# A change to a kernel

A Trainium2 kernel in raw Bass. Each change is traced through the code before it is run; then its result is given, and at the end why.

## The inputs

From the reference program:

~~~python
D_MODEL = 2048
BATCH = 1
SEQ = 256
DEPTH = 1
MEM_LEN = 256
EPS = 1e-6
D_FF = 5504
MLA_HEADS = 8
MLA_NOPE = 128
MLA_ROPE = 64
MLA_QK = MLA_NOPE + MLA_ROPE
MLA_V = 128
MLA_Q_RANK = 512
MLA_KV_RANK = 256
ROPE_BASE = 10000.0
Q_BLOCK = 128
HG_HEADS = 8
HG_DK = 128
HG_DV = 128
HG_CHUNK = 64
MLA_WIDTH = MLA_HEADS * MLA_V
HG_WIDTH = HG_HEADS * HG_DV
MIX_WIDTH = MLA_WIDTH + HG_WIDTH
HG_KW = HG_HEADS * HG_DK
IN_SIZES = (MLA_Q_RANK, MLA_KV_RANK, MLA_ROPE, HG_KW, HG_KW, HG_WIDTH, HG_WIDTH)
IN_COLS = int(sum(IN_SIZES))
IN_SPLITS = [int(v) for v in np.cumsum(IN_SIZES)[:-1]]
MEM_HEADS = 4
MEM_HD = 128
MEM_WIDTH = MEM_HEADS * MEM_HD
kernel_name = "hymba_mla_hgrn2_macaron_layer"
~~~

The reference program's inputs, by name, type and shape:

~~~text
x: float32 [1, 256, 2048]
mem: float32 [1, 256, 2048]
positions: int32 [1, 256]
ffn1_norm: float32 [1, 2048]
ffn1_w_gate: float32 [1, 2048, 5504]
ffn1_w_up: float32 [1, 2048, 5504]
ffn1_w_down: float32 [1, 5504, 2048]
mix_norm: float32 [1, 2048]
w_in: float32 [1, 2048, 4928]
mla_q_a_norm: float32 [1, 512]
mla_w_q_up: float32 [1, 512, 1536]
mla_kv_a_norm: float32 [1, 256]
mla_w_kv_up: float32 [1, 256, 2048]
mla_q_norm: float32 [1, 192]
mla_k_norm: float32 [1, 192]
mla_out_norm: float32 [1, 1024]
hg_lb_logits: float32 [2, 1024]
hg_out_norm: float32 [1, 128]
w_out: float32 [1, 2048, 2048]
xattn_norm: float32 [1, 2048]
mem_norm: float32 [1, 2048]
xattn_w_q: float32 [1, 2048, 512]
xattn_w_kv: float32 [1, 2048, 1024]
xattn_q_norm: float32 [1, 128]
xattn_k_norm: float32 [1, 128]
xattn_w_o: float32 [1, 512, 2048]
ffn2_norm: float32 [1, 2048]
ffn2_w_gate: float32 [1, 2048, 5504]
ffn2_w_up: float32 [1, 2048, 5504]
ffn2_w_down: float32 [1, 5504, 2048]
~~~

## The kernel

This version passes the check below. Parts that the changes do not touch are left out, as marked.

~~~python
from contextlib import ExitStack
from dataclasses import dataclass, field
import numpy as np
import concourse.bass as bass
from concourse import mybir
F32 = mybir.dt.float32
F32R = mybir.dt.float32r
I32 = mybir.dt.int32
U8 = mybir.dt.uint8
ALU = mybir.AluOpType
ACT = mybir.ActivationFunctionType
AX = mybir.AxisListType.X
# ... lines 13 to 47 left out
RAW_PARTS = ((0, 1), (2, 4))
MADE_PARTS = ((0, 2), (2, 4))
@dataclass
class Duo:
    f: int
    up: bool
    half: int
    block: int
    width: int
    order: str
    units: list
    plains: list
    ready: tuple = ()
    raws: list = field(default_factory=list)
    firsts: list = field(default_factory=list)
    seconds: list = field(default_factory=list)
    def steps(self):
        return [(kind, self.order[:i].count(kind)) for i, kind in enumerate(self.order)]
    def parts_at(self):
        left = self.order[self.order.rindex("u"):].count("p")
        return ("p", len(self.plains) - left + 1) if left > 1 else ("second", 0)
    def place(self, c):
        for kind, n in self.steps():
            if kind == "u":
                self.raws.append(c)
                c += 2
            else:
                self.firsts.append(c)
                c += 1
        for n in range(len(self.plains)):
            self.seconds.append(c)
            c += 1
        self.end = c
        return c
def over(ap, n):
    return ap.unsqueeze(2).broadcast_to([ap.shape[0], ap.shape[1], n])
def under(ap, n):
    return ap.unsqueeze(1).broadcast_to([ap.shape[0], n, ap.shape[1]])
def uppers(ap, level):
    return ap.rearrange("p (n u m) -> p n u m", u=2, m=2 ** (level - 1))[:, :, 1, :]
def layer(nc, a, out):
    SEQ, D = a["x"].shape[1:]
    MEM = a["mem"].shape[1]
    FF = a["ffn1_w_gate"].shape[2]
    TT, MT = SEQ // P, MEM // P
    KD, DB = D // P, D // NW
    FT, FA = FF // P, 24
    HALVES = ((0, FA), (FA, FT - FA))
    ROPE = 2 * RH
    QR = a["mla_q_a_norm"].shape[1] // P
    KR = a["mla_kv_a_norm"].shape[1] // P
    QK = a["mla_q_norm"].shape[1]
    AH = a["mla_w_q_up"].shape[2] // QK
    HG = a["hg_lb_logits"].shape[1] // P
    HH = HG // 2
    XH = a["xattn_w_o"].shape[1] // P
    SCALE, X_SCALE = float(QK) ** -0.5, float(P) ** -0.5
    ctx = ExitStack()
    with ctx:
        def sb(name, shape, dt=F32):
            return ctx.enter_context(nc.sbuf_tensor(name, shape, dt))
        def sem(name):
            return ctx.enter_context(nc.semaphore(name))
        x = sb("x_res", [P, TT, D])
        w_hi = sb("w_hi", [P, SPLIT, 4 * NW], F32R)
        stage = sb("stage", [P, 2 * TT, NW])
        gate, nat = stage[:, 0:TT, :], stage[:, TT:2 * TT, :]
        ident = sb("ident", [P, P])
        gains = sb("gains", [P, 116])
        one = sb("one", [P, 1])
        cs = sb("cos_sin", [P, 2, TT, RH])
        pe_gain = sb("pe_gain", [P, 2, ROPE])
        bound = sb("bound", [P, 2, HG])
        sums = sb("sums", [P, 82])
        rsq = sb("rsq", [P, 82])
        half = sb("minus_half", [P, 16])
        smax = sb("score_max", [P, 4, 4])
# ... lines 125 to 133 stand in the diff
        sb("ring_fence", [P, (RAW * 8 * KB + ring - nc.sbuf_base) // 4])
        raw = nc.alloc_sbuf_tensor_at("w_raw", [P, RAW, 4 * NW], F32, offset=ring)
        w_lo = nc.alloc_sbuf_tensor_at("w_lo", [P, RAW, 4 * NW], F32R, offset=ring)
        late = -(-nc.sbuf_base // 64) * 64
        sb("late_fence", [P, (2 * KB + late - nc.sbuf_base) // 4])
        level_mask = nc.alloc_sbuf_tensor_at("level_mask", [P, LEVELS, P], U8, offset=late)
        causal = nc.alloc_sbuf_tensor_at("causal", [P, SEQ], F32, offset=late + KB)
        slab_bytes = 106 * KB + 512
        base = -(-nc.sbuf_base // 64) * 64
        sb("slab_fence", [P, (slab_bytes + base - nc.sbuf_base) // 4])
        def at(name, kb, shape, dt=F32):
            n = 4
            for v in shape[1:]:
                n *= v
            assert kb * KB + n <= slab_bytes, name
            return nc.alloc_sbuf_tensor_at(name, shape, dt, offset=base + int(kb * KB))
        hT_hi = at("hT_hi", 0, [P, KD, SEQ], F32R)
        hT_lo = at("hT_lo", 16, [P, KD, SEQ], F32R)
        q_nat = at("q_nat", 0, [P, TT, AH * QK])
        kv_nat = at("kv_nat", 12, [P, TT, AH * 2 * P])
        q_pe = at("q_pe", 28, [P, TT, AH, ROPE])
        probT = at("probT", 0, [P, 2, 6 * P])
        A0 = 32
        actT_hi = at("actT_hi", A0, [P, FA, SEQ], F32R)
        actT_lo = at("actT_lo", A0 + 24, [P, FA, SEQ], F32R)
        xT = at("xT_raw", A0, [P, KD, SEQ])
        mem_nat = at("mem_nat", A0 + 32, [P, MT, D])
        pos_i = at("pos_i", A0 + 52, [P, TT], I32)
        pos_f = at("pos_f", A0 + 52.0625, [P, TT])
        freq = at("freq", A0 + 52.125, [P, RH])
        ang = at("ang", A0 + 52.5, [P, 2, TT * RH])
        turns = at("turns", A0 + 53, [P, 2, TT * RH])
        rest = at("rest", A0 + 53.5, [P, 2, TT * RH])
        lbt = at("lbt", A0 + 54, [P, 6, HG])
        mask_i = at("mask_i", A0 + 48, [P, LEVELS, P], I32)
        bT = at("bT", A0, [P, 4, SEQ])
        kxT = at("kxT", A0 + 4, [P, 4, SEQ])
        qxT = at("qxT", A0 + 8, [P, 4, SEQ])
        lfT = at("lfT", A0 + 12, [P, 4, SEQ])
        wave = at("wave", A0 + 16, [P, 2, 4 * SEQ])
        AT = at("AT", A0 + 24, [P, HG, 3, P])
        V = at("V", A0 + 36, [P, TT, HG * P])
        G = at("G", A0 + 44, [P, TT, HG * P])
        cqT_hi = at("cqT_hi", A0 + 52, [P, QR, SEQ], F32R)
        cqT_lo = at("cqT_lo", A0 + 56, [P, QR, SEQ], F32R)
        ckvT_hi = at("ckvT_hi", A0 + 60, [P, KR, SEQ], F32R)
        ckvT_lo = at("ckvT_lo", A0 + 62, [P, KR, SEQ], F32R)
        ckv_nat = at("ckv_nat", A0 + 64, [P, TT, KR * P + ROPE])
        o_hg = at("o_hg", A0 + 66.5, [P, TT, HG * P])
        qTn = at("qTn", A0, [P, AH, SEQ])
        kTn = at("kTn", A0 + 8, [P, AH, SEQ])
        qTp = [at("qTp_even", A0 + 16, [P, AH // 2, SEQ]), at("qTp_odd", 6, [P, AH // 2, SEQ])]
        kTp = at("kTp", A0 + 20, [P, AH // 2, SEQ])
        k_pe = at("k_pe", A0 + 56, [P, TT, AH, ROPE])
        q_tmp = at("q_tmp", A0 + 12, [P, 2, AH, ROPE])
        k_tmp = at("k_tmp", A0 + 66.5, [P, 2, ROPE])
        k_sq = at("k_sq", A0 + 67.5, [P, TT, ROPE])
        job = {place: at("job_" + place, A0 + kb, [P, 4 * NW]) for place, kb in (("A", 66.5), ("C", 56), ("V", 36), ("G", 44))}
        o_mla = at("o_mla", A0 + 56, [P, TT, AH * P])
        catT_hi = at("catT_hi", A0 + 24, [P, 16, SEQ], F32R)
        catT_lo = at("catT_lo", A0 + 40, [P, 16, SEQ], F32R)
        mT_hi = at("mT_hi", A0, [P, KD, MEM], F32R)
        memT = at("memT_raw", A0 + 56, [P, KD, MEM])
        mT_lo = at("mT_lo", A0 + 56, [P, KD, MEM], F32R)
        memkT = at("memkT", A0 + 16, [P, XH, MEM])
        memv = at("memv", A0 + 20, [P, MT, XH * P])
        xqT = at("xqT", A0 + 24, [P, XH, SEQ])
        x_probT = at("x_probT", A0 + 28, [P, 2, TT, 4 * P])
        xo = at("xo", A0 + 36, [P, TT, XH * P])
        xoT_hi = at("xoT_hi", A0 + 40, [P, XH, SEQ], F32R)
        xoT_lo = at("xoT_lo", A0 + 44, [P, XH, SEQ], F32R)
        hS_hi, hS_lo, hS_sum, aS_hi, aS_los, aS_sums = {}, {}, {}, {}, {}, {}
        for f, hs_lo, as_hi, as_lo in ((1, 54, 60, 67.5), (2, 56, 64, 70)):
            nh, na = H_SUMS[f], max(A_SUMS[f])
            hS_hi[f] = at(f"hS_hi_{f}", A0 + 48, [P, nh, 4, P], F32R)
            hS_lo[f] = at(f"hS_lo_{f}", A0 + hs_lo, [P, nh, 4, P], F32R)
            hS_sum[f] = at(f"hS_sum_{f}", A0 + hs_lo, [P, nh, 4, P])
            aS_hi[f] = at(f"aS_hi_{f}", A0 + as_hi, [P, na, 3, P], F32R)
            aS_los[f] = [at(f"aS_lo{n}_{f}", A0 + as_lo + 1.5 * n, [P, 3, P], F32R) for n in range(na - 1)]
            aS_los[f].append(nc.alloc_sbuf_tensor_at(f"aS_lo{na - 1}_{f}", [P, 3, P], F32R, offset=late))
            aS_sums[f] = [at(f"aS_sum{n}_{f}", A0 + as_lo + 1.5 * n, [P, 3, P]) for n in range(na - 1)]
            aS_sums[f].append(nc.alloc_sbuf_tensor_at(f"aS_sum{na - 1}_{f}", [P, 3, P], F32, offset=late))
        actT_sum = at("actT_sum", A0 + 24, [P, FA, SEQ])
        flat = [at(f"flat_{n}", A0 + kb, [P, 2, SEQ]) for n, kb in enumerate((20, 22, 16, 18))]
        memk_nat = at("memk_nat", A0 + 48, [P, MT, XH * P])
        memk = at("memk", A0 + 52, [P, MT, XH * P])
        acc = ctx.enter_context(nc.psum_tensor("acc", [P, 2, TT, NW], F32))
        tr = ctx.enter_context(nc.psum_tensor("tr", [P, 2, NW], F32))
        small = ctx.enter_context(nc.psum_tensor("small", [P, 2, NW], F32))
        loaded = [sem(f"raw_loaded{s}") for s in range(RAW)]
        hi_done = sem("hi_done")
        lo_done = sem("lo_done")
        slot_used = sem("slot_used")
        acc_taken = [sem("acc_taken0"), sem("acc_taken1")]
        tr_ready = [sem("tr_ready0"), sem("tr_ready1")]
        tr_taken = [sem("tr_taken0"), sem("tr_taken1")]
        t_hi = sem("turned_hi")
        small_ready = [sem("small_ready0"), sem("small_ready1")]
        small_taken = [sem("small_taken0"), sem("small_taken1")]
        dve_done, act_done, pool_done = sem("dve_done"), sem("act_done"), sem("pool_done")
        gains_in, rest_in, ident_in, const_in, x_in, mem_in = sem("gains_in"), sem("rest_of_gains_in"), sem("ident_in"), sem("const_in"), sem("x_in"), sem("mem_in")
        xT_in = [sem(f"xT_in{k}") for k in range(4 + 6)]
        first_in = [sem(f"first_slot_in{k}") for k in range(4 + 1)]
        first_hi, first_lo = sem("first_slot_hi"), sem("first_slot_lo")
        x_hi, x_lo = sem("x_turned_hi"), sem("x_turned_lo")
        memT_in = sem("memT_in")
        m_hi, m_lo = sem("mem_turned_hi"), sem("mem_turned_lo")
        out_done = sem("out_done")
        job_in, job_kept = ({place: sem(f"job_{name}_{place}") for place in job} for name in ("in", "kept"))
        job_made = sem("job_made")
        named = {}
        def ev(name):
            if name not in named:
                named[name] = sem(name)
            return named[name]
        GAIN_ROWS = [("ffn1_norm", KD), ("mem_norm", KD), ("mix_norm", KD), ("xattn_norm", KD), ("ffn2_norm", KD),
                     ("mla_out_norm", AH), ("hg_lb_logits", 2 * HG), ("mla_q_a_norm", QR), ("mla_kv_a_norm", KR),
                     ("xattn_q_norm", 1), ("xattn_k_norm", 1), ("hg_out_norm", 1), ("mla_q_norm", 1), ("mla_k_norm", 1)]
        col, N_ROWS = {}, 0
        for name, n in GAIN_ROWS:
            col[name] = N_ROWS
            N_ROWS += n
        NORMS = {"mem": (MT, D), "x1": (TT, D), "memk": (MT * XH, P), "x2": (TT, D), "cq": (TT, QR * P), "ckv": (TT, KR * P),
                 "q": (TT * AH, QK), "k": (TT * AH, QK), "hg": (TT * HG, P), "o_mla": (TT, AH * P), "x3": (TT, D),
                 "xq": (TT * XH, P), "x4": (TT, D)}
        at_col, c = {}, 0
        for name, (n, _) in NORMS.items():
            at_col[name] = c
            c += n
        KPE = c
        def cols(t, name, i=0, n=None):
            c = at_col[name] + i
            return t[:, c:c + (NORMS[name][0] if n is None else n)]
        slots, blocks, groups, splits, fills = {}, {}, {}, {}, {}
        count = {}
        def number(table, name, n=1):
            table[name] = count.get(id(table), 0)
            count[id(table)] = table[name] + n
        DUOS, FIRST, LAST, NAMES = [], {}, {}, {1: "x1", 2: "x4"}
        def number_ffn(f):
            number(slots, (f, "up", 0), 8)
            number(blocks, (f, "up", 0), 2)
            FIRST[f] = len(DUOS)
            for h, (f0, tiles) in enumerate(HALVES):
# ... lines 278 to 284 stand in the diff
                                                          if (f, h) == (1, 0) else
                                                          ("upupupup", [0, 2, 4, 6], [(8, 4), (12, 4), (16, 4), (20, 4)])
                                                          if h == 0 else
                                                          ("upupupp", [0, 2, 4], [(6, 4), (10, 3), (13, 3), (16, 3)]))))
            LAST[f] = len(DUOS) - 1
            c = slots[f, "up", 0] + 8
            for duo in DUOS[FIRST[f]:]:
                number(slots, (f, duo.up, duo.half, duo.block), duo.place(c) - c)
                c = duo.end
        MIX = ["hf0", "hq0", "cq", "ckv", "hi0", "hf1", "hq1", "hg0", "hi1", "hg1"]
        STEPS = LEVELS + 1
        STEP0 = {0: 11, 1: 31}
        number_ffn(1)
        number(groups, "x_in", DB)
        number(splits, "x_in", DB)
        number(slots, "mix", 4 * len(MIX))
        number(blocks, "mix", len(MIX))
        for n in ("hf0", "hq0", "cq", "ckv", "hf1", "hq1"):
            number(groups, n)
        for n in ("cq", "ckv"):
            number(splits, n)
        number(slots, "q_up", 3)
        number(blocks, "q_up", 3)
        number(slots, "kv_up", 2)
        number(blocks, "kv_up", 4)
        number(fills, "steps", 2 * STEPS)
        number(fills, "av", 2)
        for n, parts in (("cat_hg", 2), ("qn", 2), ("qp", 1), ("kn", 2), ("kp", 1)):
            number(groups, n, parts)
        number(splits, "cat_hg", 2)
        number(fills, "mla", 2 * (AH // 2))
        number(groups, "prob", AH // 2)
        for n in ("w_out_hg", "w_out"):
            number(slots, n, 2 * DB)
            number(blocks, n, DB)
        number(groups, "cat_mla", 2)
        number(splits, "cat_mla", 2)
        number(groups, "x_out", DB)
        number(splits, "x_out", DB)
        number(slots, "mem_k", 4)
        number(blocks, "mem_k", 1)
        number(slots, "xq", 4)
        number(blocks, "xq", 1)
        number(groups, "memk")
        number(slots, "mem_v", 4)
        number(blocks, "mem_v", 1)
        number(groups, "xq")
        number(fills, "xattn", 2 * (XH // 2))
        number(groups, "x_prob", XH // 2)
        number(groups, "xo")
        number(splits, "xo")
        number(slots, "w_o", DB)
        number(blocks, "w_o", DB)
        number(groups, "x_o", DB)
        number(splits, "x_o", DB)
        number_ffn(2)
        fetches = [1] * DUOS[-1].end
        fetches[0] = 0
        for duo in DUOS:
            for r in duo.raws:
                fetches[r], fetches[r + 1] = 2 if duo.up else 1, 0
            for n in duo.ready:
                fetches[duo.raws[n] + 1] = 1
        M = slots["mix"]
        def landed(c):
            return 16 * sum(fetches[c % RAW:c + 1:RAW])
        GB = {f: blocks[f, "up", 0] % 2 for f in (1, 2)}
        PARTS = [small[:, 0, :], small[:, 1, :], tr[:, 1, :]]
        short = [c for d in DUOS for slots_ in (d.firsts, d.seconds) for c, (_, tiles) in zip(slots_, d.plains) if tiles == 2]
        def freed(c, i):
            return 2 * (c - SPLIT) + (2 if c - SPLIT in short else i + 1)
        def unit_number(m, n):
            return sum(len(d.raws) - len(d.ready) for d in DUOS[:m]) + sum(i not in DUOS[m].ready for i in range(n))
        def job_of(d, n):
            return JOBS.index((d.half, d.block, n))
        def sums_before(f):
            return (f - 1) * (H_SUMS[1] + sum(A_SUMS[1]))
# ... lines 362 to 391 left out
        def _(sp):
# ... lines 393 to 400 left out
            def load_duos(f):
                wg, wu, wd = (a[f"ffn{f}_w_{n}"][0] for n in ("gate", "up", "down"))
                for m in range(FIRST[f], LAST[f] + 1):
# ... lines 404 to 432 left out
                    for kind, n in d.steps():
                        if kind == "u" and n in d.ready:
                            load_ready(d.raws[n], d.units[n], n)
                            continue
                        if kind == "u":
                            load_unit(d.raws[n], d.units[n])
# ... lines 439 to 488 left out
            def job_weights(j):
                h, b, n = JOBS[j]
                place, earlier = JOB_PLACES[j], JOB_PLACES[:j].count(JOB_PLACES[j])
# ... lines 492 to 496 left out
                if place == "A" and JOB_STEPS[j] > 24:
# ... lines 498 to 502 left out
            def job_store(j):
                h, b, n = JOBS[j]
                place, w = JOB_PLACES[j], min(4, HALVES[h][1] - 4 * b) * P
# ... lines 506 to 508 left out
            def jobs_around(m):
                for j, step in enumerate(JOB_STEPS):
                    if m == step + 6:
                        job_store(j)
                for j, step in enumerate(JOB_STEPS):
# ... lines 514 to 540 left out
            for place in sorted(job):
                sp.wait_ge(job_kept[place], 16 * JOB_PLACES.count(place))
# ... lines 543 to 636 left out
        def _(act):
# ... lines 638 to 708 left out
                ins.then_inc(ev("sums_hi"), 1)
            def flat_x():
                for n in range(H_SUMS[2]):
                    act.wait_ge(tr_ready[n % 2], groups["x_o"] + n // 2 + 1)
                    for m in range(2):
                        k = 2 * n + m
                        nc.scalar.activation(flat[n][:, m, :], tr[:, n % 2, m * SEQ:(m + 1) * SEQ], ACT.Copy,
                                             scale=gains[:, col["ffn2_norm"] + k:col["ffn2_norm"] + k + 1])
                    if n == 1:
                        turned_hi(hT_hi, 0, groups["x_o"], 0, gain=col["ffn2_norm"])
                        hi(slots["w_o"] + 3, 0, 4, NW)
            def flat_first():
                for k in range(2 * H_SUMS[1]):
                    ins = nc.scalar.activation(flat[k // 2][:, k % 2, :], xT[:, k, :], ACT.Copy,
                                               scale=gains[:, col["ffn1_norm"] + k:col["ffn1_norm"] + k + 1])
                ins.then_inc(ev("flat_first"), 1)
            def hi_raw(c, width):
                act.wait_ge(loaded[c % RAW], landed(c))
                for i, (k0, k1) in enumerate(RAW_PARTS):
                    act.wait_ge(slot_used, freed(c, i))
                    nc.scalar.activation(piece(w_hi, c % SPLIT, k0, k1, width), piece(raw, c % RAW, k0, k1, width), ACT.Copy).then_inc(hi_done, 1)
            def hi_made(c, n, width):
                if n is None:
                    act.wait_ge(loaded[c % RAW], landed(c))
                for i, (k0, k1) in enumerate(MADE_PARTS):
                    if n is not None:
                        act.wait_ge(ev("combined"), 2 * n + i + 1)
                    act.wait_ge(slot_used, freed(c, i))
                    nc.scalar.activation(piece(w_hi, c % SPLIT, k0, k1, width), piece(raw, c % RAW, k0, k1, width), ACT.Copy).then_inc(hi_done, 1)
            def turn_round_hi(m, r):
                d, (b, tiles) = DUOS[m], turned_block(m)
                n = min(2, tiles - 2 * r)
                act.wait_ge(ev("turn_ready"), 2 * turns_of(m) + r + 1)
                v = 2 * b + r
                if v < A_SUMS[d.f][d.half]:
                    act.wait_ge(ev("sums_made"), sums_number(m, max(0, v - 3)))
                    nc.scalar.activation(flat[v % 4][:].rearrange("p k t -> p (k t)"), tr[:, 0, :], ACT.Copy)
                nc.scalar.activation(actT_hi[:, 4 * b + 2 * r:4 * b + 2 * r + n, :], tr[:, 0, 0:n * SEQ].rearrange("p (k t) -> p k t", k=n),
                                     ACT.Copy).then_inc(ev("turn_hi"), 1)
            def first_part(m, width):
                act.wait_ge(slot_used, 2 * (DUOS[m].raws[-1] + 2))
                if DUOS[m].up and turns_in(DUOS[m]):
                    act.wait_ge(ev("nat_done"), turns_of(m) + 1)
                nc.scalar.activation(gate[:, 0, 0:width], PARTS[0][:, 0:width], ACT.Copy).then_inc(ev("first_part"), 1)
            def duos(f):
                m0 = FIRST[f]
                hi_raw(DUOS[m0].raws[0], NW)
                hi_made(DUOS[m0].raws[0] + 1, unit_number(m0, 0), NW)
                for m in range(m0, LAST[f] + 1):
                    d = DUOS[m]
                    w = d.width
                    for kind, n in d.steps():
                        if f == 1 and m == 1 and (kind, n) == ("u", 1):
                            squares_mem(0)
                        if kind == "u" and n:
                            hi_raw(d.raws[n], w)
                            hi_made(d.raws[n] + 1, None if n in d.ready else unit_number(m, n), w)
                        if kind == "p":
                            hi(d.firsts[n], 0, d.plains[n][1], w)
                        if n == 1 and turns_in(d):
                            turn_round_hi(m, "up".index(kind))
                        if (kind, n) == d.parts_at():
                            first_part(m, w)
                    for n, (k, tiles) in enumerate(d.plains):
                        if d.up and n == 2:
                            for t in range(TT):
                                act.wait_ge(ev("first_taken"), TT * m + t + 1)
                                nc.scalar.activation(gate[:, t, 0:w], gate[:, t, 0:w], ACT.Silu,
                                                     scale=cols(rsq, NAMES[f], t, 1)).then_inc(ev("gated"), 1)
                        hi(d.seconds[n], 0, tiles, w)
                        if ("second", n) == d.parts_at():
                            first_part(m, w)
                        if f == 1 and m == 1 and n == 0:
                            squares_mem(1)
                        if m == LAST[1] and n in (1, 2):
                            turned_hi(hT_hi, 4 * (n - 1), groups["x_in"] + n - 1, 0, gain=col["mix_norm"])
                    if m < LAST[f]:
                        e = DUOS[m + 1]
# ... lines 787 to 793 stand in the diff
                    if f == 1 and s < 4:
                        first_slots(s)
                    elif not (f == 2 and s == 0):
                        hi(c + s, 0, 4, NW)
                    if f == 1 and s == 5:
                        flat_first()
                    if f == 2 and s < 6:
                        entry(name, s)
                if f == 1:
                    act.wait_ge(x_in, 16 * TT)
                    square_sums("x1", x)
                for n in range(H_SUMS[f]):
                    sums_hi(sums_before(f) + n, [(hS_hi[f][:, n], hS_sum[f][:, n])])
                hi(c + 7, 0, 4, NW)
                act.wait_ge(ev("rsq_" + name), 1)
                act.wait_ge(slot_used, 2 * (c + 4))
                for t in range(TT):
                    ins = nc.scalar.activation(gate[:, t, :], acc[:, B % 2, t, :], ACT.Silu, scale=cols(rsq, name, t, 1))
                ins.then_inc(acc_taken[B % 2], 1)
            def first_slots(s):
                for k in range(4):
                    if s == 0:
                        act.wait_ge(xT_in[k], 16)
                        x_turned(k)
                        act.wait_ge(first_in[k], 16)
                        nc.scalar.activation(w_hi[:, 0, k * NW:(k + 1) * NW], raw[:, 0, k * NW:(k + 1) * NW], ACT.Copy).then_inc(first_hi, 1)
                    else:
                        if k % 2 == 0:
                            act.wait_ge(xT_in[2 + 2 * s + k // 2], 16)
                        x_turned(4 * s + k)
                        if k % 2:
                            hi(s, 0, 4, NW, part=k // 2)
                if s == 0:
                    act.wait_ge(first_hi, 4)
                    act.sem_inc(hi_done, 2)
            def x_turned(k):
                nc.scalar.activation(hT_hi[:, k, :], xT[:, k, :], ACT.Copy,
                                     scale=gains[:, col["ffn1_norm"] + k:col["ffn1_norm"] + k + 1]).then_inc(x_hi, 1)
            def mem_turned(q):
                act.wait_ge(memT_in, 16)
                for c in range(4 * q, 4 * q + 4):
                    nc.scalar.activation(mT_hi[:, c, :], memT[:, c, :], ACT.Copy,
                                         scale=gains[:, col["mem_norm"] + c:col["mem_norm"] + c + 1]).then_inc(m_hi, 1)
            def bound_exps():
                act.wait_ge(ev("lb_shifted"), 1)
                nc.scalar.activation(lbt[:, 3:5, :], lbt[:, 1:3, :], ACT.Exp).then_inc(ev("lb_exp"), 1)
            def angles():
                act.wait_ge(ev("angles"), 1)
                nc.scalar.activation(cs[:].rearrange("p k t f -> p k (t f)"), rest[:], ACT.Sin).then_inc(ev("cos_sin"), 1)
            nc.scalar.dma_start(gains[:, 0:KD], a["gain_columns"][:, 0:KD]).then_inc(gains_in, 16)
            nc.scalar.dma_start(xT[:, 1, :], a["x_turned"][:, 1, :]).then_inc(xT_in[1], 16)
            nc.scalar.dma_start(gains[:, KD:N_ROWS], a["gain_columns"][:, KD:N_ROWS]).then_inc(rest_in, 16)
            act.wait_ge(pool_done, 1)
            nc.scalar.activation(ssum[:, 0, 0:1], half[:, 0:1], ACT.Copy)
            act.wait_ge(gains_in, 16)
            first_pair(1)
            act.wait_ge(rest_in, 16)
            duos(1)
            def mixer(m):
                if m == 0:
                    turned_hi(hT_hi, 8, groups["x_in"] + 2, 0, gain=col["mix_norm"])
                if m < 4:
                    entry("x2", m)
                if m == 4:
                    bound_exps()
                if m == 10:
                    angles()
                if m >= 5 and (m - 5) % 4 == 0 and (m - 5) // 4 < len(MIX):
                    b = (m - 5) // 4
                    n = MIX[b]
                    kind, h = n[:2], n[-1]
                    if b == 0:
                        act.wait_ge(ev("rsq_x2"), 1)
                    dst, func = {
                        "hf": (lambda t: gate[:, t, :], ACT.Sigmoid), "hq": (lambda t: nat[:, t, :], ACT.Copy),
                        "cq": (lambda t: gate[:, t, :], ACT.Copy), "ck": (lambda t: ckv_nat[:, t, :], ACT.Copy),
                        "hi": (lambda t: V[:, t, int(h) * NW:(int(h) + 1) * NW], ACT.Copy),
                        "hg": (lambda t: G[:, t, int(h) * NW:(int(h) + 1) * NW], ACT.Silu)}[kind]
                    if n in ("hi0", "hg0"):
                        act.wait_ge(job_kept[n[1] == "i" and "V" or "G"], 16 * JOB_PLACES.count(n[1] == "i" and "V" or "G"))
# ... lines 874 to 890 left out
                if m == 18:
                    act.wait_ge(job_kept["C"], 16 * JOB_PLACES.count("C"))
# ... lines 893 to 1074 left out
        def _(dve):
# ... lines 1076 to 1128 left out
            def combine(c, n, width):
                b, made = raw[:, c % RAW, :].rearrange("p (k n) -> p k n", k=4)[:, :, 0:width], raw[:, (c + 1) % RAW, :].rearrange("p (k n) -> p k n", k=4)[:, :, 0:width]
                dve.wait_ge(loaded[c % RAW], landed(c))
                dve.wait_ge(slot_used, 2 * (c + 1 - RAW + 1))
                v.tensor_tensor(made[:, 0:2, :], b[:, 1:4:2, :], b[:, 0:2, :], ALU.subtract).then_inc(ev("combined"), 1)
                dve.wait_ge(ev("combined"), 2 * n + 1)
                done(v.tensor_tensor(made[:, 2, :], b[:, 3, :], made[:, 0, :], ALU.subtract))
                done.wait()
                v.tensor_tensor(made[:, 3, :], b[:, 2, :], made[:, 2, :], ALU.subtract).then_inc(ev("combined"), 1)
            def lo_parts(c, parts, width, unit=None):
                for i, (k0, k1) in enumerate(parts):
                    if unit is not None and i == 1:
                        dve.wait_ge(ev("combined"), 2 * unit + 2)
                    dve.wait_ge(hi_done, 2 * c + i + 1)
                    v.tensor_tensor(piece(w_lo, c % RAW, k0, k1, width), piece(raw, c % RAW, k0, k1, width),
                                    piece(w_hi, c % SPLIT, k0, k1, width).bitcast(F32), ALU.subtract).then_inc(lo_done, 1)
# ... lines 1145 to 1170 left out
                d = DUOS[m]
                dve.wait_ge(slot_used, 2 * (d.firsts[-1] + 1))
                for t in range(TT):
                    if d.up:
                        w = d.width
                        dve.wait_ge(ev("parts_taken"), m + 1)
                        v.tensor_tensor(gate[:, t, 0:w], acc[:, GB[d.f], t, 0:w], gate[:, t, 0:w], ALU.add).then_inc(ev("first_taken"), 1)
                    else:
                        at_ = slice(2 * d.block * NW, (2 * d.block + 1) * NW)
                        v.scalar_tensor_tensor(x[:, t, at_], acc[:, GB[d.f], t, :], 0.5, x[:, t, at_], ALU.mult, ALU.add).then_inc(ev("first_taken"), 1)
            def take_parts(m):
                d, w = DUOS[m], DUOS[m].width
                p6, p7, p5 = PARTS[1][:, 0:w], PARTS[2][:, 0:w], acc[:, 1 - GB[d.f], 1, 0:w]
                dve.wait_ge(ev("first_part"), m + 1)
                done(v.tensor_tensor(nat[:, 0, 0:w], p6, gate[:, 0, 0:w], ALU.add))
                done.wait()
                done(v.tensor_tensor(gate[:, 1, 0:w], p7, nat[:, 0, 0:w], ALU.add))
                done(v.tensor_tensor(nat[:, 0, 0:w], p5, nat[:, 0, 0:w], ALU.add))
                done.wait()
                v.tensor_tensor(nat[:, 1, 0:w], p5, gate[:, 1, 0:w], ALU.add).then_inc(ev("parts_taken"), 1)
            def add_parts(m):
                d = DUOS[m]
                done.wait()
                dve.wait_ge(ev("parts_taken"), m + 1)
                for t, side, part in ((0, 0, gate[:, 0, :]), (1, 0, gate[:, 1, :]), (0, 1, nat[:, 0, :]), (1, 1, nat[:, 1, :])):
                    at_ = slice((2 * d.block + side) * NW, (2 * d.block + side + 1) * NW)
                    done(v.scalar_tensor_tensor(x[:, t, at_], part, 0.5, x[:, t, at_], ALU.mult, ALU.add))
                done.wait()
            def duos(f):
                m0, b0 = FIRST[f], blocks[f, "up", 0]
                v0 = unit_number(m0, 0)
                combine(DUOS[m0].raws[0], v0, NW)
                lo_parts(DUOS[m0].raws[0], RAW_PARTS, NW, v0)
                lo_parts(DUOS[m0].raws[0] + 1, MADE_PARTS, NW)
                for m in range(m0, LAST[f] + 1):
                    d = DUOS[m]
                    w = d.width
                    if m == m0:
                        dve.wait_ge(slot_used, 2 * (slots[f, "up", 0] + 8))
                        dve.wait_ge(acc_taken[GB[f]], b0 // 2 + 1)
                        for t in range(TT):
                            ins = v.scalar_tensor_tensor(nat[:, t, :], acc[:, 1 - GB[f], t, :], cols(rsq, NAMES[f], t, 1), gate[:, t, :],
                                                         ALU.mult, ALU.mult)
                            if t == TT - 1:
                                done(ins)
                        done.wait()
                        dve.sem_inc(acc_taken[1 - GB[f]], 1)
                        dve.sem_inc(ev("nat_done"), 1)
                    else:
                        take_second(m - 1)
                    for kind, n in d.steps():
                        if kind == "u" and n:
                            if n in d.ready:
                                lo_parts(d.raws[n], RAW_PARTS, w)
                            else:
                                combine(d.raws[n], unit_number(m, n), w)
                                lo_parts(d.raws[n], RAW_PARTS, w, unit_number(m, n))
                            if n == 1 and turns_in(d):
                                turn_round_lo(m, 0)
                            lo_parts(d.raws[n] + 1, MADE_PARTS, w)
                        if kind == "p":
                            lo_parts(d.firsts[n], PLAIN_PARTS[d.plains[n][1]], w)
                            if n == 0 and m > m0 and DUOS[m - 1].up:
                                multiply_up(m - 1)
                            if n == 1 and turns_in(d):
                                turn_round_lo(m, 1)
                        if (kind, n) == d.parts_at():
                            take_parts(m)
                    for n, (k, tiles) in enumerate(d.plains):
                        if n == 2:
                            if not d.up:
                                add_parts(m)
                            take_first(m)
                        lo_parts(d.seconds[n], PLAIN_PARTS[tiles], w)
                        if ("second", n) == d.parts_at():
                            take_parts(m)
                        if m == LAST[1] and n in (1, 2):
# ... lines 1248 to 1257 stand in the diff
                        lo_parts(e.raws[0] + 1, MADE_PARTS, e.width)
            def first_pair(f):
                c, name = slots[f, "up", 0], NAMES[f]
                for s in range(8):
                    if f == 1 and s < 4:
                        first_slots(s)
                    elif not (f == 2 and s == 0):
                        lo(c + s, 0, 4, NW)
                    if f == 2:
                        entry(name, s, c)
                    if s == 5:
                        if f == 1:
                            dve.wait_ge(ev("flat_first"), 1)
                        for n in range(H_SUMS[f]):
                            token_sums(hS_sum[f][:, n, 0, :], [hS_sum[f][:, n, i, :] for i in range(1, 4)], flat[n])
                    if s == 6:
                        for n in range(H_SUMS[f]):
                            sums_lo(sums_before(f) + n, [(hS_lo[f][:, n], hS_sum[f][:, n], hS_hi[f][:, n])])
            def first_slots(s):
                for k in range(4):
                    x_turned(4 * s + k)
                    if s == 0:
                        dve.wait_ge(first_hi, k + 1)
                        v.tensor_tensor(w_lo[:, 0, k * NW:(k + 1) * NW], raw[:, 0, k * NW:(k + 1) * NW],
                                        w_hi[:, 0, k * NW:(k + 1) * NW].bitcast(F32), ALU.subtract).then_inc(first_lo, 1)
                    elif k % 2:
                        lo(s, 0, 4, NW, part=k // 2)
                if s == 0:
                    dve.wait_ge(first_lo, 4)
                    dve.sem_inc(lo_done, 2)
            def x_turned(k):
                c = col["ffn1_norm"] + k
                dve.wait_ge(x_hi, k + 1)
                v.scalar_tensor_tensor(hT_lo[:, k, :], xT[:, k, :], gains[:, c:c + 1], hT_hi[:, k, :].bitcast(F32),
                                       ALU.mult, ALU.subtract).then_inc(x_lo, 1)
            def mem_turned(q):
                for c in range(4 * q, 4 * q + 4):
                    g = col["mem_norm"] + c
                    dve.wait_ge(m_hi, c + 1)
                    v.scalar_tensor_tensor(mT_lo[:, c, :], memT[:, c, :], gains[:, g:g + 1], mT_hi[:, c, :].bitcast(F32),
                                           ALU.mult, ALU.subtract).then_inc(m_lo, 1)
            def memory_keys(s):
                k = memk_nat[:].rearrange("p t (h c) -> p (t h) c", h=XH)
                sq = memk[:].rearrange("p t (h c) -> p (t h) c", h=XH)
                if s == 2:
                    dve.wait_ge(acc_taken[blocks["mem_k"] % 2], blocks["mem_k"] // 2 + 1)
                    done(v.tensor_tensor(sq, k, k, ALU.mult))
                    done.wait()
                    v.tensor_reduce(cols(sums, "memk"), sq, AX, ALU.add).then_inc(ev("sums_memk"), 1)
                if s == 3:
                    dve.wait_ge(ev("rsq_memk"), 1)
                    dve.wait_ge(ev("sums_memk"), 1)
                    v.tensor_tensor(sq, k, over(cols(rsq, "memk"), P), ALU.mult).then_inc(ev("memk"), 1)
            def bound_shifted():
                L = gains[:, col["hg_lb_logits"]:col["hg_lb_logits"] + 2 * HG].rearrange("p (l h) -> p l h", l=2)
                done(v.tensor_tensor(lbt[:, 0, :], L[:, 0, :], L[:, 1, :], ALU.max))
                done.wait()
                v.tensor_tensor(lbt[:, 1:3, :], L, under(lbt[:, 0, :], 2), ALU.subtract).then_inc(ev("lb_shifted"), 1)
            def angles():
                dve.wait_ge(const_in, 16 * (3 + TT + 2))
                done(v.tensor_copy(level_mask[:], mask_i[:]))
                done(v.tensor_copy(pos_f[:], pos_i[:]))
                done.wait()
                for k in range(2):
                    for t in range(TT):
                        done(v.tensor_scalar(ang[:, k, t * RH:(t + 1) * RH], freq[:], pos_f[:, t:t + 1], None, ALU.mult))
                done.wait()
                for k in range(2):
                    done(v.tensor_scalar(turns[:, k, :], ang[:, k, :], 1.0 / TWO_PI, 0.25 * k, ALU.mult, ALU.add))
                for shift in (ROUND, -ROUND):
                    done.wait()
                    done(v.tensor_scalar(turns[:], turns[:], shift, None, ALU.add))
                done.wait()
                for n, part in enumerate((PI_1, PI_2, PI_3)):
                    done(v.scalar_tensor_tensor(rest[:], turns[:], -part, ang[:] if n == 0 else rest[:], ALU.mult, ALU.add))
                    done.wait()
                done(v.tensor_scalar(rest[:, 1, :], rest[:, 1, :], TWO_PI / 4, None, ALU.add))
# ... lines 1335 to 1378 left out
            def mixer(m):
# ... lines 1380 to 1409 left out
                if m == 14:
                    dve.wait_ge(job_kept["C"], 16 * JOB_PLACES.count("C"))
# ... lines 1412 to 1453 left out
            def recurrence_outputs(h):
# ... lines 1455 to 1464 left out
                if h == 0:
                    dve.wait_ge(job_kept["A"], 16 * JOB_PLACES.count("A"))
# ... lines 1467 to 1471 left out
            def job_tiles(j):
                h, b, n = JOBS[j]
                return job[JOB_PLACES[j]].rearrange("p (k n) -> p k n", k=4)[:, :, 0:min(4, HALVES[h][1] - 4 * b) * P]
            def job_first(j):
                b = job_tiles(j)
                dve.wait_ge(job_in[JOB_PLACES[j]], 32 * (JOB_PLACES[:j].count(JOB_PLACES[j]) + 1))
# ... lines 1478 to 1487 left out
            for m in range(40):
                lo(M + m, 0, 4, MIX_WIDTH[MIX[m // 4]])
                if m in JOB_STEPS:
                    job_first(JOB_STEPS.index(m))
                mixer(m)
                if m in JOB_STEPS:
                    job_second(JOB_STEPS.index(m))
# ... lines 1495 to 1680 left out
        def _(pe):
# ... lines 1682 to 1742 left out
            def unit(m, n, middle=None):
                d = DUOS[m]
                c, k, w = d.raws[n], d.units[n], d.width
# ... lines 1746 to 1751 left out
                first, last = n == 0, n == len(d.raws) - 1
                T2, T4 = (3, 2) if n in d.ready else (2, 3)
# ... lines 1754 to 2177 left out
~~~

## The check

Each version is built for the chip and then run in the instruction-level simulator with its race detector on. The run must end, and the outputs must be finite and agree with the reference within bounds. A version can fail by a data race, a semaphore race, a deadlock, NaN or inf, wrong values, a read of memory that it has not written, or a refusal by the build. The simulator fills memory that was never written with NaN and refuses most reads of bytes that still belong to an earlier tile.

## Change 1, to the kernel above

~~~diff
--- before.py
+++ after.py
@@ -125,9 +125,9 @@
         ssum = sb("score_sum", [P, 4, 4])
         srec = sb("score_rec", [P, 4, 4])
         H_SUMS, A_SUMS = {1: 3, 2: 4}, {1: (5, 3), 2: (4, 3)}
-        READY = {(0, 1): (2, 3), (0, 2): (2, 3), (0, 3): (2, 3), (0, 4): (2, 3), (0, 5): (3,), (1, 0): (3,), (1, 4): (3,)}
+        READY = {(0, 1): (0, 2), (0, 2): (0, 2), (0, 5): (0,), (1, 0): (0,), (1, 4): (0,)}
         JOBS = [(h, b, n) for (h, b), ns in READY.items() for n in ns]
-        JOB_STEPS, JOB_PLACES = [2, 5, 8, 11, 14, 17, 20, 24, 28, 32, 36], list("ACVAVAGGGAA")
+        JOB_STEPS, JOB_PLACES = [2, 5, 8, 20, 24, 28, 32], list("ACVGGGA")
         kept = nc.dram_tensor("kept_sums", [len(JOBS), P, 4 * NW], F32, kind="Internal").ap()
         KB = 1024
         ring = -(-nc.sbuf_base // 64) * 64
@@ -278,7 +278,7 @@
                 for b in range(1 - h, -(-tiles // 4)):
                     ready = READY.get((h, b), ()) if f == 2 else ()
                     DUOS.append(Duo(f, True, h, b, min(4, tiles - 4 * b) * P,
-                                    *(("upupuup", [0, 2, 4, 6], [(8, 3), (11, 3), (14, 2)], ready) if ready else
+                                    *(("upupuup", [0, 2, 4, 6], [(8, 2), (10, 3), (13, 3)], ready) if ready else
                                       ("upupup", [0, 2, 4], [(6, 4), (10, 3), (13, 3)]))))
                 for j in range(DB // 2):
                     DUOS.append(Duo(f, False, h, j, NW, *(("upupupupup", [0, 2, 4, 6, 8], [(10, 3), (13, 3), (16, 3), (19, 3), (22, 2)])
@@ -787,7 +787,7 @@
                         hi_raw(e.raws[0], e.width)
                         for v in new_sums(m):
                             sums_hi(sums_number(m, v), [(aS_hi[f][:, v], aS_sums[f][v][:]), (actT_hi[:, 2 * v, P:SEQ], actT_sum[:, 2 * v, P:SEQ])])
-                        hi_made(e.raws[0] + 1, unit_number(m + 1, 0), e.width)
+                        hi_made(e.raws[0] + 1, None if 0 in e.ready else unit_number(m + 1, 0), e.width)
             def first_pair(f):
                 c, name, B = slots[f, "up", 0], NAMES[f], blocks[f, "up", 0]
                 for s in range(7):
@@ -1248,10 +1248,11 @@
                             turned_lo(hT_hi, hT_lo, 4 * (n - 1), groups["x_in"] + n - 1, 0, splits["x_in"] + n - 1, 0, gain=col["mix_norm"])
                     if m < LAST[f]:
                         e = DUOS[m + 1]
-                        combine(e.raws[0], unit_number(m + 1, 0), e.width)
+                        if 0 not in e.ready:
+                            combine(e.raws[0], unit_number(m + 1, 0), e.width)
                         for n in new_sums(m):
                             token_sums(actT_sum[:, 2 * n, P:SEQ], [aS_sums[f][n][:, i, :] for i in range(3)], flat[n % 4])
-                        lo_parts(e.raws[0], RAW_PARTS, e.width, unit_number(m + 1, 0))
+                        lo_parts(e.raws[0], RAW_PARTS, e.width, None if 0 in e.ready else unit_number(m + 1, 0))
                         for n in new_sums(m):
                             sums_lo(sums_number(m, n), [(aS_los[f][n][:], aS_sums[f][n][:], aS_hi[f][:, n]),
                                                         (actT_lo[:, 2 * n, P:SEQ], actT_sum[:, 2 * n, P:SEQ], actT_hi[:, 2 * n, P:SEQ])])
~~~

### Trace

1. The diff, hunk by hunk.
 - READY, JOBS, JOB_STEPS, JOB_PLACES: the precomputed units become n=0 and 2 for (0,1) and (0,2), and n=0 for (0,5), (1,0), (1,4). JOBS drops from 11 to 7, as do the places and `kept`. Touches the job_* tiles, `job_in`, `job_kept`, `kept`.
 - Duo for a ready block: plains become (8,2), (10,3), (13,3). Touches `short`.
 - ACT tail of `duos`: `hi_made` gets None when 0 is in `e.ready`, so it waits on `loaded` instead of `combined`.
 - DVE tail of `duos`: `combine` is skipped, and `lo_parts` gets unit None, when 0 is in `e.ready`.

2. Job counts. 2+2+1+1+1 = 7 jobs, 7 steps, and "ACVGGGA" has 7 letters. Every printed wait on `job_kept` uses `JOB_PLACES.count(...)`: A 2, C 1, V 1, G 3. The G steps 20, 24, 28 stand as before. Before, they held list positions 6 to 8 and G also counted 3, so the ACT wait at "hg0" (m = 5+4*7 = 33) asks for 48 in both versions. The last store comes at m = 32+6 = 38, inside 40 steps. C stays at step 5, and V now ends at step 8 instead of 14. The branch `if place == "A" and JOB_STEPS[j] > 24` now serves step 32 alone. Its body is left out. The counts agree.

3. Plains. Units begin at k = 0, 2, 4, 6 and cover tiles 0 to 7. Plains cover 8-9, 10-12, 13-15, which is 16 tiles. In order "upupuup" the last u is at index 5, leaving one p, so `parts_at` gives ("second", 0). That second slot now has 2 tiles. `short` is derived from `d.plains` and holds these slots, so `freed` gives the full count 2*(c-SPLIT)+2 for both parts. A 2-tile plain was in use before, as (14,2), so `PLAIN_PARTS[2]` has a user already. Closed by `short`.

4. Tail hunks, middle trip. Take e = the (0,2) duo of f=2, ready (0,2). ACT runs `hi_raw(raws[0])`, then `hi_made(raws[0]+1, None)`, which waits `loaded[c % RAW] >= landed(c)`. For ready units `fetches[d.raws[n] + 1] = 1`, so `landed` counts the kept-sum DMA. DVE skips `combine`, then `lo_parts(raws[0], RAW_PARTS, w, None)` has no `combined` wait. `lo_parts` of the made slot follows `hi_done`, which follows the load. Unit 1 gets the number `unit_number(m,1)` = `unit_number(m,0)`, because n=0 is excluded; no combine ran for unit 0, so that is consistent.

5. First trip: who handles unit 0 of the first duo of f=2? The tail handles `e = DUOS[m + 1]` for m >= m0, so never DUOS[m0] itself. The block range is `range(1 - h, ...)`, so h=0 starts at b=1. DUOS[FIRST[2]] is therefore (2, up, h=0, b=1), and `READY.get((0, 1))` is (0, 2). Unit 0 of that duo is ready.

6. The heads of both `duos` functions are printed and unchanged. ACT: `hi_made(DUOS[m0].raws[0] + 1, unit_number(m0, 0), NW)`, with no None. DVE: `combine(DUOS[m0].raws[0], v0, NW)`, then `lo_parts(..., NW, v0)`. Formerly (0,1) had ready (2,3), so its unit 0 did need the combine. Now it does not, yet it still runs. For f=1 `ready` is empty and the heads are right.

7. What fills slot raws[0]+1? The SP loop has `if kind == "u" and n in d.ready: load_ready(d.raws[n], d.units[n], n)` with no exclusion of n=0, and `fetches[d.raws[0] + 1]` is 1. So one DMA lands in `raw[:, (raws[0]+1) % RAW]`. The body of `load_ready` is left out, but `hi_made(..., None)` waits for exactly this transfer, which fixes its target.
 DVE's `combine` writes `made = raw[:, (c + 1) % RAW, :]` after `loaded[c % RAW] >= landed(c)` and `slot_used >= 2*(c+2-RAW)`. Neither wait involves `loaded[(c+1) % RAW]`. The first wait covers slot c only, and the second covers the former user of the slot. The Trainium skill's DMA page says only the full completion count shows that data has landed, and that count is not awaited here. The DMA write and the DVE writes hit the same bytes unordered. ACT's `hi_made` with a number also reads the slot on `combined` alone, without the load.

8. Could the DMA be ordered before the combine through slot c's semaphore? Slots c and c+1 use different `loaded` entries, and completion is not FIFO per issuing engine by the same page. Nothing closes it.

9. Counts of `combined`. Units in f=1: 5 up duos of 3, 2 down of 5, 5 up of 3, 2 down of 3, giving 15+10+15+6 = 46, so v0 = 46. The stray combine lifts `combined` from 92 to 94. Unit 1 of m0 then has `unit_number(m0, 1)` = 46, and ACT waits for 93 and 94, both already reached. ACT's `hi_made(raws[1]+1, 46)` can read the made slot before DVE's `combine(raws[1], 46)` has written it. The remaining waits, `slot_used` through `freed(c, i)` and the `hi_raw` load, do not involve that combine. This is a second race, and the count stays two ahead for every later unit of f=2.

10. Deadlock as an alternative: extra increments only loosen the `combined` waits, and the `loaded` totals are met by their own DMAs. No printed wait becomes unreachable. Wrong values could follow too, but the race detector meets the conflicts first.

11. Forecast: the f=2 head of `duos` was not adapted to a ready unit 0. The DVE combine collides with the kept-sum DMA in raw slot raws[0]+1, and ACT's next made-slot read loses its order after the combine. The unordered accesses exist on every schedule, so a data race is expected first. Wrong values or a counting complaint on `combined` rank behind it.

Verdict before the run: it fails with a data race (chance of passing: 4 in 100).

### Result

The version failed with a data race.

~~~text
RaceCondition: Single-core race (core 0)
WRITE(w_raw_49) without proper synchronization with prior op WRITE(w_raw_49) that updates raw_loaded0 to 784, but this WRITE only waited on raw_loaded0 >= 768. The prior op is SDMA packets on HWDGE queue of SP (qSPDynamicHW) engines 0,1,2,3,4,5,6,7,8,9,10,11,12,13,14,15 (#314 on engine 0).
Prior Instruction I-716 :  SP DMACopy wait:S[slot_used]>=554 out=[dt.float32@w_raw_49_set:[[12288, 128], [1, 2048]]] in=[dt.float32@kept_sums_set:[[2048, 128], [1, 2048]]] queue=qSPDynamicHW mode=Copy oob_is_err=True cce_op=AluOpType.bypass single_packet=False ant_dge_precooked=True  update:S[raw_loaded0]+=16
Current Instruction I-7448 : DVE TensorTensor wait:S[slot_used]>=554 out=[dt.float32@w_raw_49_set:[[12288, 128], [1, 1024]]] in=[dt.float32@w_raw_49_set+10752:[[12288, 128], [1024, 2], [1, 512]], dt.float32@w_raw_49_set+10240:[[12288, 128], [1, 1024]]] op=AluOpType.subtract  update:S[combined]++1
~~~

## Trying a fix

Steps 5 to 7 found this: with c = 281, the unadapted DVE head's combine I-7448 waits slot_used>=554 and writes raw slot 282 % 6 = 0, where kept-sum DMA I-716 brings raw_loaded0 to 784. Both heads need the tail's ready-unit test, which also cures step 9's count.

~~~diff
--- before.py
+++ after.py
@@ -754,5 +754,5 @@
                 m0 = FIRST[f]
                 hi_raw(DUOS[m0].raws[0], NW)
-                hi_made(DUOS[m0].raws[0] + 1, unit_number(m0, 0), NW)
+                hi_made(DUOS[m0].raws[0] + 1, None if 0 in DUOS[m0].ready else unit_number(m0, 0), NW)
                 for m in range(m0, LAST[f] + 1):
                     d = DUOS[m]
@@ -1200,6 +1200,7 @@
                 m0, b0 = FIRST[f], blocks[f, "up", 0]
                 v0 = unit_number(m0, 0)
-                combine(DUOS[m0].raws[0], v0, NW)
-                lo_parts(DUOS[m0].raws[0], RAW_PARTS, NW, v0)
+                if 0 not in DUOS[m0].ready:
+                    combine(DUOS[m0].raws[0], v0, NW)
+                lo_parts(DUOS[m0].raws[0], RAW_PARTS, NW, None if 0 in DUOS[m0].ready else v0)
                 lo_parts(DUOS[m0].raws[0] + 1, MADE_PARTS, NW)
                 for m in range(m0, LAST[f] + 1):
~~~

Without the stray combine, the DMA is the slot's only producer; ACT waits for its full landing, and DVE follows through hi_done. The combined count reaches 92 before the second network, so unit 1 again waits for its own 93 and 94. For the first network nothing changes. The remaining risk is left-out code: the PE order of a ready unit 0, or the two-tile plain now placed first. That risk is moderate, and a pass is more likely. Chance of passing: 80 in 100.

The patched version passed the check.

The run confirms that both heads now suit a ready unit 0, and that the feared left-out PE order and first two-tile plain raise no fault in the check; the patched version was not run on a chip. The patch cures the fault: the stray `combine` and its two counts are gone, and ACT waits for the load itself. It adds no extra order and keeps the whole change. No run tested the ACT and DVE hunks separately.

## Why change 1 failed

The Trainium skill's DMA page gives the rule: only the full completion count shows that data has landed, so a compute write to a slot under load has to be ordered after that load, for instance after its full count by the engine's own wait or through another engine that waited. In the passing kernel block (0, 1) had (2, 3), so no kept sums were loaded for its unit 0 and the `combine` in the DVE head was that made slot's only producer.

A chip can be harmed too: the count two ahead lets ACT read unit 1's made slot before its combine. Whether the reported pair alone spoils values depends on job and PE code left out (not run).

The trace in hindsight. The forecast was right, and steps 5 to 8 decided it. The message bears out step 8: the slots use different `loaded` entries, places 5 and 0. Recounting gives 46 units before f=2, `combined` 92 to 94, and G store waits of 48, as written. Step 7 inferred the target of `load_ready`, whose body is left out; the message's DMA from `kept_sums` settles it. The second race in step 9 is not in the message (not run alone); in the patched version unit 0 of the first f=2 duo is neither combined nor counted, so unit 1's waits for 93 and 94 again need its own combine.

To carry over. When a table of precomputed units gains the index 0, check the loop's prologue as well as its tail: the first duo's unit 0 is handled before the loop, and a leftover combine both writes the loaded slot with no order against its load and shifts the numbered semaphore.
